# A change to a kernel

A Trainium2 kernel in raw Bass. Each change is traced through the code before it is run; then its result is given, and at the end why.

## The inputs

From the reference program:

~~~python
D_MODEL = 1024
BATCH = 1
SEQ = 1024
DEPTH = 1
DEC_BATCH = 8
DEC_SEQ = 1
PAST_LEN = 8192
PAGE_SIZE = 128
D_CONV = D_MODEL // 2
CONV_W = 31
D_GMLP = D_MODEL // 2
GMLP_HEADS = 8
GMLP_HEAD_DIM = D_GMLP // GMLP_HEADS
CHUNK = 128
IN_W = 2 * D_CONV + 2 * D_GMLP + 2 * D_MODEL
PEER_HEADS = 8
N_KEYS = 128
N_EXPERTS = N_KEYS * N_KEYS
D_KEY = 256
TOPK = 16
PEER_BLOCK = 128
EPS = 1e-6
kernel_name = "hybrid_conv_gmlp_peer_adaln_step"
_drawn_inputs = setup_inputs
def setup_inputs(seed: int = 0) -> dict:
    key = jax.random.key(seed)
    ks = jax.random.split(key, 32)
    def nrm(k, shape, scale):
        return scale * jax.random.normal(k, shape, jnp.float32)
    L = DEPTH
    return {
        "x_prompt": nrm(ks[0], (BATCH, SEQ, D_MODEL), 1.0),
        "x_sample": nrm(ks[1], (DEC_BATCH, DEC_SEQ, D_MODEL), 1.0),
        "state_conv": nrm(ks[2], (DEPTH, DEC_BATCH, CONV_W - 1, D_CONV), 0.5),
        "c_prompt": nrm(ks[3], (BATCH, D_MODEL), 1.0),
        "c_sample": nrm(ks[4], (DEC_BATCH, D_MODEL), 1.0),
        "w_ada": nrm(ks[5], (L, D_MODEL, 6 * D_MODEL), 0.5 * D_MODEL ** -0.5),
        "b_ada": nrm(ks[6], (L, 6 * D_MODEL), 0.02),
        "g_mix": 1.0 + nrm(ks[7], (L, D_MODEL), 0.05),
        "w_in": nrm(ks[8], (L, D_MODEL, IN_W), D_MODEL ** -0.5),
        "w_dw": nrm(ks[9], (L, CONV_W, D_CONV), CONV_W ** -0.5),
        "b_dw": nrm(ks[10], (L, D_CONV), 0.02),
        "g_cn": 1.0 + nrm(ks[11], (L, D_CONV), 0.05),
        "b_cn": nrm(ks[12], (L, D_CONV), 0.02),
        "w_conv_out": nrm(ks[13], (L, D_CONV, D_MODEL), D_CONV ** -0.5),
        "g_v": 1.0 + nrm(ks[14], (L, D_GMLP), 0.05),
        "b_v": nrm(ks[15], (L, D_GMLP), 0.02),
        "w_s": nrm(ks[16], (L, GMLP_HEADS, CHUNK, CHUNK), CHUNK ** -0.5),
        "b_s": 1.0 + nrm(ks[17], (L, GMLP_HEADS, CHUNK), 0.1),
        "w_gmlp_out": nrm(ks[18], (L, D_GMLP, D_MODEL), D_GMLP ** -0.5),
        "w_out": nrm(ks[19], (L, D_MODEL, D_MODEL), D_MODEL ** -0.5),
        "g_ffn": 1.0 + nrm(ks[20], (L, D_MODEL), 0.05),
        "w_q": nrm(ks[21], (L, D_MODEL, PEER_HEADS * D_KEY), D_MODEL ** -0.5),
        "k1": nrm(ks[22], (L, N_KEYS, D_KEY // 2), (D_KEY // 2) ** -0.5),
        "k2": nrm(ks[23], (L, N_KEYS, D_KEY // 2), (D_KEY // 2) ** -0.5),
        "u_tab": nrm(ks[24], (L, N_EXPERTS, D_MODEL), D_MODEL ** -0.5),
        "v_tab": nrm(ks[25], (L, N_EXPERTS, D_MODEL), (PEER_HEADS * TOPK) ** -0.5),
        "g_final": 1.0 + nrm(ks[26], (D_MODEL,), 0.05),
    }
def setup_inputs(seed=0):
    import zlib
    import numpy as np
    out = dict(_drawn_inputs(seed))
    spreads = {}
    factors = {'b_dw': 8.0,
     'g_cn': 8.0,
     'b_cn': 8.0,
     'b_v': 2.855,
     'b_s': 3.538,
     'g_ffn': 8.0,
     'w_q': 4.125,
     'k1': 4.097,
     'k2': 4.193,
     'u_tab': 4.589,
     'v_tab': 4.108}
    for name, (base, spread) in spreads.items():
        noise = np.random.default_rng([zlib.crc32(name.encode()), seed]).standard_normal(out[name].shape)
        drawn = base * np.exp(spread * noise) if base else spread * noise
        out[name] = __import__('jax').numpy.asarray(drawn.astype(out[name].dtype))
    for name, factor in factors.items():
        out[name] = (out[name] * factor).astype(out[name].dtype)
    return out
~~~

## The kernel

This version passes the check below. Parts that the changes do not touch are left out, as marked.

~~~python
from contextlib import ExitStack
import numpy as np
import concourse.bass as bass
from concourse import mybir
D = 1024
NP = 1024
NS = 8
NT = NP + NS
P = 128
KC = D // P
DC = 512
CC = DC // P
W = 31
NB = NP // P
NBT = NB + 1
H = 8
HD = 64
NCH = 2 * H
TOP = 16
NKEY = 128
EPS = 1e-6
ROWS = [16, 8, 5, 4, 3, 2, 2, 2] + [1] * 8
NC = sum(ROWS)
LOW = -3.0e38
NSLOT = H * TOP
# ... lines 26 to 38 stand in the diff
NQ = P // QUAD
PAIRS = NSLOT * P // (2 * P)
HALF = PAIRS // 2
SPAIRS = NS // 2
# ... lines 43 to 51 stand in the diff
def totals(g):
    nb, ng = g.nb, g.ng
    out = {}
    for names, n in (("sum_sq xs_ready xT_mm nT_done", 2 * nb), ("mean_sq root", 2),
                     ("gate_mm lin_mm sig_a a_done u_mm u_done", CC * ng), ("sig_y y_done", CC),
                     ("v_mm v_stat v_root v_done sg_mm sg_done t2b_mm n2_done sm_diff sm_exp routes", nb),
# ... lines 58 to 63 left out
    for _ in range(n):
        yield
def place(at):
    if SAMPLE_AT <= at < SAMPLE_AT + SPAIRS:
        return None, 0, at - SAMPLE_AT
    at -= SPAIRS if at >= SAMPLE_AT else 0
    return at // PAIRS, at % PAIRS // HALF, at % HALF
def half_start(h):
    return HALF * h + (SPAIRS if h >= 2 * (NB - 1) else 0)
def buffer_plan():
    plan, uses, newest = [], [0] * ROWS_2, [None] * ROWS_2
    for at in range(NPAIRS):
        tiles = []
        for _ in range(2):
# ... lines 78 to 84 left out
PLAN = buffer_plan()
def build(nc, t):
# ... lines 87 to 89 left out
    with ctx:
        def sb(name, shape, dt=f32):
            return ctx.enter_context(nc.sbuf_tensor(name, shape, dt))
        def part(area, at, *shape):
            names = "abc"[:len(shape)]
            spec = "p (%s) -> p %s" % (" ".join(names), " ".join(names))
            return area[:, at:at + int(np.prod(shape))].rearrange(spec, **dict(zip(names, shape)))
        big = sb("big", [P, 6 * 2 * D + KC * GX])
# ... lines 98 to 124 stand in the diff
        sgt = part(w1, 1024, CC, P)
        rbc = w1[:, 2048:2048 + GX]
        xs = part(w1, 0, 2, D)
        qbuf = part(w1, 0, 2, GX)
        qs = part(w1, 2 * GX, NCH, NS)
        rep_s = part(w1, 2 * GX + NCH * NS, 4, NKEY)
# ... lines 131 to 135 left out
        gt1_b = part(arena, CC * AW, 1, D)[:, 0, :]
        gt1_c = w2[:, 0:D]
# ... lines 138 to 141 left out
        gate = sb("gate", [P, 4, NQ, QUAD])
        gate_n = sb("gate_n", [P, NSLOT])
        sigc = gate[:, 0, :, :].rearrange("p a b -> p (a b)")[:, 0:KC * (1 + NS)].rearrange("p (k n) -> p k n", k=KC)
        wd = sb("wd", [P, 8, QUAD])
        mask = sb("mask", [P, QUAD])
# ... lines 147 to 149 left out
        eye8 = sb("eye8", [P, NS, NS])
# ... lines 151 to 169 left out
        gel = sb("gel", [P, 8])
        idxs = sb("idxs", [P, NS], u32)
        gsT = sb("gsT", [P, NS])
        sT = sb("sT", [P, 2, 32])
        wmask = sb("wmask", [P, NS, NS])
# ... lines 175 to 184 stand in the diff
            return ps[:, b:b + 2, :].rearrange("p b n -> p (b n)")
        def pair(i):
            return 2 + 2 * (i % 3)
        group_names = """sum_sq mean_sq root xs_ready xT_mm nT_done gate_mm lin_mm sig_a a_done
            u_mm u_done v_mm v_stat v_root v_done sg_mm sg_done conv gb_mm ob_mm sig_b mb_done mean_mm yc sq_act
            var_mm std_act yn_done sig_y y_done ga_mm oa_mm sig_g m_done wo_mm x1_done gt_mm gt_done t2b_mm n2_done
            q_mm q_done s_mm s_done sm_diff sm_exp routes tables""".split()
        S = {n: ctx.enter_context(nc.semaphore(n)) for n in group_names}
        S |= {f"{n}{g}": ctx.enter_context(nc.semaphore(f"{n}{g}")) for n in ("x_in", "out_x1") for g in range(1, LAST + 1)}
# ... lines 194 to 198 left out
        s_piece = [ctx.enter_context(nc.semaphore(f"piece{i}")) for i in range(RING_1)]
# ... lines 200 to 202 left out
        def group(n, blocks, tg, xn, tables):
# ... lines 204 to 208 left out
            g.np = g.nf * P
            g.S = {k: S[k] for k in group_names}
            g.S |= {k: S[f"{k}{n}"] for k in ("x_in", "out_x1")}
            g.base = {}
            for ahead in GROUPS:
                g.base = {k: g.base.get(k, 0) + v for k, v in totals(ahead).items()}
# ... lines 215 to 232 stand in the diff
            i = b - group_of(b).blocks[0]
            return slice(i * P, i * P + width(b))
        w_in, pieces, first_piece = t["w_in"], [], {}
        ada_piece = []
        def ada_pieces(lo, hi):
            for i in range(lo, hi):
# ... lines 239 to 264 left out
        def piece(n):
# ... lines 266 to 268 left out
        for n in range(len(pieces)):
            slot = n % (RING_1 if n < first_piece[2] else RING)
            ahead = last_user.get(slot)
            slot_of.append(slot)
            user_ahead.append(ahead)
            turn_of.append(0 if ahead is None else turn_of[ahead] + 1)
            last_user[slot] = n
        def home(n):
            slot = slot_of[n]
            if slot < RING:
                return wring[:, slot * PIECE:(slot + 1) * PIECE]
# ... lines 280 to 318 stand in the diff
                n, count = front_steps[at]
                ahead = min(count, 1 + int(share * count))
                for _ in range(ahead):
                    next(fronts[n], None)
                finish(at)
                for _ in range(count - ahead):
                    next(fronts[n], None)
                if n and at == last_step[n]:
# ... lines 327 to 340 stand in the diff
        @block.sync
        def _(sp):
            for name, dst in (("cT", cT[:, :, 0:1 + NS]), ("bada", bada[:]), ("gmix", gmix[:]), ("gffn", gffn[:])):
                sp.dma_start(dst, t[name]).then_inc(S["c_in"], 16)
            sp.dma_start(xn1[:, 0, :], t["x"][0:P, :]).then_inc(S["x_in1"], 16)
            def load(n):
                kind, src, col, _, _ = pieces[n]
                if user_ahead[n] is not None:
                    done, count = pieces[user_ahead[n]][3:]
                    sp.wait_ge(done, count)
                sp.dma_start(home(n), src[col]).then_inc(s_piece[slot_of[n]], 16)
            for n in range(4):
                load(n)
            sp.dma_start(wdw[:], t["w_dw"]).then_inc(S["small_in"], 16)
            sp.dma_start(cvec[:], t["cvec"]).then_inc(S["small_in"], 16)
            sp.dma_start(keys[:], t["keys"]).then_inc(S["small_in"], 16)
            sp.dma_start(wsT, t["wsT"]).then_inc(S["small_in"], 16)
            for c in range(CC):
                sp.dma_start(full_s[:, c, :, 0:W - 1], t["state_T"][:, c, :, :]).then_inc(S["small_in"], 16)
            for h in range(H):
                at = slice(HD * (h % 2), HD * (h % 2) + HD)
                sp.dma_start(bs[at, h // 2, :], t["b_s"][h:h + 1, :].broadcast_to([HD, P])).then_inc(S["small_in"], 16)
                sp.dma_start(w00[at, h // 2:h // 2 + 1], t["w_s00"][h:h + 1, :].broadcast_to([HD, 1])
                             ).then_inc(S["small_in"], 16)
            for i, name in enumerate(("g_v", "b_v")):
                sp.dma_start(rowv[:, i, :], t[name].broadcast_to([P, DC])).then_inc(S["small_in"], 16)
            def spill(g):
                sp.wait_ge(*g.to("x1_done", 4 * g.nb))
                for b in g.blocks:
                    w = width(b)
                    sp.dma_start(t["x1_rows"][b * P:b * P + w, :], g.xn[0:w, b - g.blocks[0], :]).then_inc(g.S["out_x1"], 16)
            def with_spill(n, g):
# ... lines 373 to 415 stand in the diff
                w = width(b)
                sp.dma_start(x1_again(b)[0:w, :], t["x1_rows"][b * P:b * P + w, :]).then_inc(S["x1_back"], 16)
            sp.dma_start(gfin, t["g_final"].broadcast_to([P, D])).then_inc(S["gfin_in"], 16)
            for n, b in enumerate(finals):
                w = width(b)
                sp.wait_ge(S["y_ready"], n + 1)
                sp.dma_start(t["out_y"][b * P:b * P + w, :], x1_again(b)[0:w, :]).then_inc(S["out_y"], 16)
            sp.wait_ge(S["out_y"], 16 * NBT)
        @block.tensor
        def _(pe):
# ... lines 426 to 428 left out
            def ada_turn(n):
                pe.wait_ge(S["ada_row"], n + 1)
                for j in range(2):
                    at = (2 * n + j) * (1 + NS)
                    mm = mmul(ps[:, 1, at:at + 1 + NS], mod_rows[:, (2 * n + j) * P:(2 * n + j + 1) * P],
                              mask[:, 0:1 + NS], start=True, stop=True)
                mm.then_inc(S["adaT_mm"], 1)
            def ada(lo, hi):
                for i in range(lo, hi):
# ... lines 438 to 440 left out
                    for n in range(KC):
                        q, c = n % NQ, 2 * (n % NQ) + n // NQ
                        mm = mmul(ps[QUAD * q:QUAD * (q + 1), 7 * (i % 2), 0:256], cT[:, c, :],
                                  piece(ada_piece[i])[:, c, :], start=(n < NQ), stop=(n >= NQ))
                    mm.then_inc(S["ada_mm"], 1)
# ... lines 446 to 452 left out
            def front(g):
                s, tg, ng, nb = g.S, g.tg, g.ng, g.nb
                n = first_piece[g.n]
                def tiles(n, col, gi, out, done, src=nT, k=KC):
                    for c in range(k):
                        mm = mmul(out, piece(n)[:, c, col:col + P], src[:, c, gi * tg:(gi + 1) * tg],
# ... lines 459 to 463 left out
                def norm(turn):
                    yield from gap(nb + 7)
                    for i, b in enumerate(g.blocks):
# ... lines 467 to 470 left out
                        for c in range(KC):
                            mm = nc.tensor.transpose(bank2(pair(i))[:, c * P:c * P + w], xs[0:w, i % 2, c * P:(c + 1) * P],
# ... lines 473 to 504 left out
                for i, b in enumerate(g.blocks):
                    for half in range(2):
                        for c in range(KC):
                            mm = mmul(ps[0:width(b), 2 + i % 6, half * 256:(half + 1) * 256], nT[:, c, cols(b)],
# ... lines 509 to 520 left out
                for i, b in enumerate(g.blocks):
                    if i >= 3:
                        pe.wait_ge(*g.to("sg_done", i - 2))
                    for c in range(CC):
                        if b < NB:
                            mm = mmul(bank2(pair(i))[:, 256 * c:256 * (c + 1)], v_tm[:, i, c * P:(c + 1) * P],
# ... lines 527 to 608 left out
                for i, b in enumerate(g.blocks):
# ... lines 610 to 612 left out
                    for c in range(KC):
                        mm = nc.tensor.transpose(bank2(pair(i))[0:w, c * P:(c + 1) * P], nT[:, c, cols(b)], ident[:])
# ... lines 615 to 618 left out
                for ch in range(NCH + 3):
# ... lines 620 to 625 left out
                            yield from tiles(n + ch // 2, (ch % 2) * P, gi, ps[:, 2 + 2 * (ch % 2) + gi, 0:tg], s["q_mm"])
                    else:
                        yield from gap(2 * ng)
                    if ch >= 2 and ch - 2 < NCH:
# ... lines 630 to 633 left out
                        for i in range(g.nf):
                            mm = mmul(ps[:, 6 + k % 2, i * P:(i + 1) * P], qbuf[:, k % 2, i * P:(i + 1) * P],
# ... lines 636 to 639 left out
                if g.n == LAST:
                    pe.wait_ge(*g.to("q_done", NCH))
                    for ch in range(NCH):
                        mm = mmul(ps[0:NS, 2 + ch // 4, (ch % 4) * P:(ch % 4 + 1) * P], qs[:, ch, :], keys[:, ch % 2, :],
# ... lines 644 to 646 left out
                    for c in range(KC):
                        mm = nc.tensor.transpose(bank2(6)[0:NS, c * P:(c + 1) * P], mod[:, 5 * KC + c, 1:1 + NS], ident[:])
# ... lines 649 to 652 left out
            def value(at):
                b, half, m = place(at)
                rows = [row(tile[0]) for tile in PLAN[at]]
                pe.wait_ge(S["weights"], at + 1)
                if b is None:
                    if m == 0:
                        pe.wait_ge(S["acc_read"], 2 * (NB - 1) - 1)
                    for k in (2 * m, 2 * m + 1):
                        for h in range(2):
                            mm = mmul(ps[QUAD * h:QUAD * h + NS, 0, :], wmask[:, k, :],
                                      rows[k % 2][:, D + 512 * h:D + 512 * (h + 1)],
                                      start=(k == 0), stop=(k == NS - 1))
                else:
# ... lines 666 to 669 left out
                    for h in range(2):
                        for jj in range(2):
                            j = 2 * h + jj
                            mm = mmul(ps[QUAD * j:QUAD * (j + 1), half, :], wd[:, 2 * (at % 4) + jj, :],
# ... lines 674 to 676 left out
            def sample_x(k):
                if k >= 3:
                    pe.wait_ge(S["dots"], SAMPLE_AT + (k - 3) // 2 + 1)
                for half in range(2):
                    mm = mmul(ps[:, pair(k) + half, :], ident[0:NS, k:k + 1].broadcast_to([NS, P]),
# ... lines 682 to 684 left out
            def begin(at):
                b, _, m = place(at)
# ... lines 687 to 692 left out
        def _(act_):
            ac = nc.scalar.activation
            k_ = [0]
            act_.wait_ge(S["c_in"], 64)
            ac(sigc, cT[:, :, 0:1 + NS], ACT.Sigmoid).then_inc(S["sigmoid_c"], 1)
# ... lines 698 to 702 left out
            def replicate(h, c):
                b, half = h // 2, h % 2
                j, q = 2 * half + c // NQ, c % NQ
                if c == 0:
                    g = group_of(b)
                    act_.wait_ge(*g.to("n2_done", b - g.blocks[0] + 1))
                    if h >= 2:
                        act_.wait_ge(S["dots"], half_start(h - 2) + HALF)
# ... lines 711 to 714 left out
            def front(g):
                s, tg, ng, nb = g.S, g.tg, g.ng, g.nb
                if g.n >= 2:
                    yield from gap(2)
                def norm(turn):
# ... lines 720 to 733 stand in the diff
                    act_.wait_ge(*g.to("mean_sq", turn + 1))
                    lo, hi = g.blocks[0], g.blocks[-1] + 1
                    ac(stat[:, 1, lo:hi], stat[:, 0, lo:hi], ACT.Sqrt).then_inc(s["root"], 1)
                    if g.n == 1 and turn == 0:
                        ada_rows(0, 8)
                    yield from gap(5 + 2 * nb)
                if g.n >= 2:
                    act_.wait_ge(*before[g.n].to("q_mm", NCH * before[g.n].ng))
                    act_.wait_ge(*before[g.n].to("t2b_mm", before[g.n].nb))
                yield from norm(0)
                yield from gap(5)
                for i in range(CC * ng):
                    yield from gap(3)
                    act_.wait_ge(*g.to("gate_mm", i + 1))
                    if i >= 2:
                        act_.wait_ge(*g.to("a_done", i - 1))
# ... lines 750 to 752 left out
                    ac(sig[:, i % 2, 0:tg], ps[:, pair(i), 0:tg], ACT.Tanh, scale=0.5).then_inc(S["act_chain"], 1)
                    act_.wait_ge(S["act_chain"], k_[0])
                    ac(sig[:, i % 2, 0:tg], sig[:, i % 2, 0:tg], ACT.Copy, scale=0.5, bias=0.5).then_inc(s["sig_a"], 1)
                    yield
                yield from gap(5)
                if g.n >= 2:
                    act_.wait_ge(*before[g.n].to("routes", before[g.n].nb))
                for i in range(CC * ng):
# ... lines 761 to 763 left out
                    ac(uT[:, c, gi * tg:(gi + 1) * tg], ps[:, 2 + i % 6, 0:tg], ACT.Copy).then_inc(s["u_done"], 1)
# ... lines 765 to 833 left out
                for ch in range(NCH + 3):
                    yield from gap(2 * ng - 1)
                    if ch < NCH:
                        act_.wait_ge(*g.to("q_mm", ng * (ch + 1)))
# ... lines 838 to 850 left out
                if g.n == LAST:
                    act_.wait_ge(*g.to("gt_mm", 2))
                    act_.wait_ge(*g.to("x1_done", 4 * nb))
                    ac(gts, bank2(6)[0:NS, :], ACT.Copy).then_inc(s["gt_done"], 1)
# ... lines 855 to 857 left out
            def numerators(g):
                for turn, i in enumerate(g.order):
                    act_.wait_ge(*g.to("sm_diff", turn + 1))
                    ac(gate_n[:], gate_n[:], ACT.Exp).then_inc(g.S["sm_exp"], 1)
                    yield
            for g in GROUPS:
                g.numerators = numerators(g)
            for _ in front(G1):
# ... lines 866 to 873 stand in the diff
                act_.wait_ge(S["x2_done"], n + 1)
                if n >= 2:
                    act_.wait_ge(S["fin_sq"], n - 1)
                ac(part(w2, 0, 2, D)[0:w, n % 2, :], x1_again(b)[0:w, :], ACT.Square, accum_out=stat[0:w, 0, n:n + 1]
                   ).then_inc(S["fin_sq"], 1)
# ... lines 879 to 885 stand in the diff
                if at in exps:
# ... lines 887 to 896 stand in the diff
            root(2, NB, NBT)
        @block.gpsimd
        def _(pool):
            gp = nc.gpsimd
# ... lines 901 to 906 left out
            gp.memset(eye8[:], 0.0).then_inc(S["pool_chain"], 1)
# ... lines 908 to 913 left out
            gp.affine_select(out=wsT, in_=wsT, compare_op=ALU.is_ge, fill=0.0, base=0,
                             pattern=[[0, H], [1, P]], channel_multiplier=-1).then_inc(S["masked"], 1)
# ... lines 916 to 918 left out
            for at in range(NPAIRS):
                b, half, m = place(at)
                if b == 0 and half == 0 and m % 8 == 0:
                    pool.wait_ge(S["first_ids"], m // 8 + 1)
                elif b is None and m == 0:
                    pool.wait_ge(S["idxs_ready"], 1)
                elif m == 0 and half == 0 and b > 0:
# ... lines 926 to 935 stand in the diff
                        pool.wait_ge(S["rows_used"], earlier + 1)
                    if b is None:
                        fetch(r, idxs[:, 2 * m + jj:2 * m + jj + 1])
                    else:
                        fetch(r, eid[:, b % 4, 2 * half + jj, m:m + 1])
        @block.vector
        def _(dve):
# ... lines 943 to 959 left out
            v.tensor_tensor(cT[:, :, 0:1 + NS], cT[:, :, 0:1 + NS], sigc, ALU.mult).then_inc(S["silu"], 1)
            def modulation(lo, hi, turn):
                dve.wait_ge(S["adaT_mm"], hi // 2)
# ... lines 963 to 970 left out
            def front(g):
                s, tg, ng, nb = g.S, g.tg, g.ng, g.nb
                lo, hi = g.blocks[0], g.blocks[-1] + 1
                if g.n >= 2:
                    yield from gap(4)
                def norm(turn):
                    scale, shift = ((scale1, 0), (scale2, 3))[turn]
# ... lines 978 to 1237 left out
                for a in range(9):
                    n_ = ROWS[a] if a < 8 else 8
                    def first(x):
# ... lines 1241 to 1259 left out
            def route(g, turn):
# ... lines 1261 to 1302 left out
                dve.wait_ge(*g.to("sm_exp", turn + 1))
# ... lines 1304 to 1310 left out
                last.then_inc(s["routes"], 1)
                dve.wait_ge(*g.to("routes", turn + 1))
# ... lines 1313 to 1315 left out
            def dots(at):
                b, half, m = place(at)
                if b is not None and m == 0:
                    dve.wait_ge(S["xr_ready"], 2 * b + half + 1)
                for jj in range(2):
                    r, turn, _ = PLAN[at][jj]
                    x = xr[:, 2 * half + jj, :]
                    dve.wait_ge(s_row[r], 16 * (turn + 1))
                    if b is None:
                        dve.wait_ge(S["xb_mm"], 2 * m + jj + 1)
                        x = bank2(pair(2 * m + jj))
                    c = 2 * (at % 4) + jj
                    last = v.scalar_tensor_tensor(out=row(r)[:, 0:D], in0=row(r)[:, 0:D], scalar=1.0, in1=x,
                                                  op0=ALU.mult, op1=ALU.mult, accum_out=act[:, c:c + 1])
                last.then_inc(S["dots"], 1)
# ... lines 1331 to 1347 stand in the diff
            def take_acc(n):
                dve.wait_ge(S["rows_used"], ends[n] + 1)
                for h in range(2):
                    part_ = slice(512 * h, 512 * (h + 1))
                    if n == 2 * (NB - 1):
                        out, acc, by = xn2[0:NS, SB, part_], ps[QUAD * h:QUAD * h + NS, 0, :], gts[:, part_]
                    else:
                        b, half = (n - (n > 2 * (NB - 1))) // 2, (n - (n > 2 * (NB - 1))) % 2
# ... lines 1356 to 1366 left out
            def mean_squares(turn, lo, hi):
                dve.wait_ge(S["fin_sq"], hi)
                v.tensor_scalar(stat[:, 0, lo:hi], stat[:, 0, lo:hi], 1.0 / D, EPS, ALU.mult, ALU.add
                                ).then_inc(S["fin_ms"], 1)
            def y(n):
                b = finals[n]
                w = width(b)
                v.scalar_tensor_tensor(out=x1_again(b)[0:w, :], in0=x1_again(b)[0:w, :], scalar=stat[0:w, 2, n:n + 1],
                                       in1=gfin[0:w, :], op0=ALU.mult, op1=ALU.mult).then_inc(S["y_ready"], 1)
            def early_norm():
                dve.wait_ge(S["x1_back"], 16 * NBT)
# ... lines 1378 to 1392 left out
            def to_slots():
# ... lines 1394 to 1396 left out
                    last = v.transpose(sT[at, 1, :], gate_n[0:32, at])
                link(last)
                link(v.tensor_copy(gsT[:], sT[:, 1, 0:NS]))
                v.tensor_copy(idxs[:], sT[:, 0, 0:NS]).then_inc(S["idxs_ready"], 1)
# ... lines 1401 to 1418 stand in the diff
            take_acc(2 * NB)
            dve.wait_ge(S["acc_read"], 2 * NB + 1)
            x2(NB)
            mean_squares(2, NB, NBT)
# ... lines 1423 to 1481 left out
~~~

## The check

Each version is built for the chip and then run in the instruction-level simulator with its race detector on. The run must end, and the outputs must be finite and agree with the reference within bounds. A version can fail by a data race, a semaphore race, a deadlock, NaN or inf, wrong values, a read of memory that it has not written, or a refusal by the build. The simulator fills memory that was never written with NaN and refuses most reads of bytes that still belong to an earlier tile.

## Change 1, to the kernel above

~~~diff
--- before.py
+++ after.py
@@ -26,13 +26,15 @@
 RING = 3
 RING_1 = 7
 PIECE = 2048
-STARTS = [0, 1, 3, 6]
+STARTS = [0, 2, 5]
 NB1 = STARTS[-1]
 NBL = NBT - NB1
 SB = NBL - 1
 GT = (NBL - 1) * P + NS
-GX = 3 * P
-AGAIN = 3
+NBG = max(b - a for a, b in zip(STARTS, STARTS[1:]))
+NBM = max(NBG, NBL)
+GX = max(NBG * P, GT)
+AW = max(NBG, NBL - 1) * P + W - 1
 ROWS_1, ROWS_2 = 7, 10
 LAST = len(STARTS)
 QUAD = 32
@@ -43,9 +45,10 @@
 NPAIRS = NB * PAIRS + SPAIRS
 SAMPLE_AT = (NB - 1) * PAIRS
 ROUTE_PIECES = 10
-HEAVY = 3
-FRONT_AT = {2: (0, PAIRS - 4), 3: (PAIRS, 3 * PAIRS - 4), 4: (3 * PAIRS + 12, 5 * PAIRS - 8)}
-WIDE_AT = 5 * PAIRS
+NORM_STEP = 2
+WIDE_AT = NB1 * PAIRS
+PE_BASE, DVE_BASE = 1.6, 3.0
+ROUTE_LOADS = [1.6, 1.6, 3.9, 3.6, 5.5, 5.5, 5.5, 8.4, 0.7, 3.5]
 class Group:
     def to(self, name, n):
         return self.S[name], self.base.get(name, 0) + n
@@ -98,27 +101,29 @@
         nT = part(big, 6 * 2 * D, KC, GX)
         mod_rows = big[:, 0:6 * D]
         gt1_a = big[:, 6 * D:7 * D]
-        sq_a = part(big, 7 * D, 1, D)
-        row7 = sb("row7", [P, 2 * D])
-        mbuf = sb("mbuf", [P, 3200])
+        squares = part(big, 6 * 2 * D, KC * GX // D, D)
+        more_rows = sb("more_rows", [P, (ROWS_1 - 6) * 2 * D]) if ROWS_1 > 6 else None
+        tables_at = 2 * NBG * H * NC
+        mbuf_size = max(KC * GX, tables_at + NBG * H * TOP + H * NC, NBL * H * TOP + H * NC + 2 * TOP * NC)
+        mbuf = sb("mbuf", [P, mbuf_size])
         mT = part(mbuf, 0, KC, GX)
         wring = sb("wring", [P, RING * PIECE])
-        AW = GX + W - 1
-        arena = sb("arena", [P, CC * AW + 3 * D + 2 * TOP * NC])
+        arena_size = max(CC * (AW + 2 * GX) + NBM * DC, CC * AW + NBL * D + 2 * TOP * NC)
+        arena = sb("arena", [P, arena_size])
         aT = part(arena, 0, CC, AW)
         yT = part(arena, CC * AW, CC, GX)
-        v_tm = part(arena, CC * (AW + GX), 3, DC)
-        uT = part(arena, CC * (AW + GX) + 3 * DC, CC, GX)
+        v_tm = part(arena, CC * (AW + GX), NBM, DC)
+        uT = part(arena, CC * (AW + GX) + NBM * DC, CC, GX)
         ysq = part(arena, CC * (AW + GX), CC, GX)
         x_first = part(arena, CC * AW, NBL, D)
-        eq = part(arena, CC * AW + 3 * D, 2, TOP, NC)
-        xn2 = part(arena, CC * AW + 3 * D + 2 * TOP * NC - NBL * D, NBL, D)
+        eq = part(arena, arena_size - 2 * TOP * NC, 2, TOP, NC)
+        xn2 = part(arena, arena_size - NBL * D, NBL, D)
         xn1 = sb("xn1", [P, NB1, D])
         xr = sb("xr", [P, NQ, D])
-        v16 = part(arena, 0, 3, NCH, TOP)
-        i16f = part(arena, 3 * NCH * TOP, 3, NCH, TOP)
+        v16 = part(arena, 0, NBM, NCH, TOP)
+        i16f = part(arena, NBM * NCH * TOP, NBM, NCH, TOP)
         i16 = i16f.bitcast(u32)
-        rep = part(arena, 6 * NCH * TOP, 4, NKEY)
+        rep = part(arena, 2 * NBM * NCH * TOP, 4, NKEY)
         w1 = sb("w1", [P, 3 * D])
         sig, prod = part(w1, 0, 2, 512), part(w1, 1024, 2, 512)
         conv_s = w1[:, 2048:2048 + CC * NS * W].rearrange("p (c s k) -> p c s k", c=CC, s=NS)
@@ -175,10 +180,10 @@
         def row(r):
             if r < 6:
                 return big[:, r * 2 * D:(r + 1) * 2 * D]
-            if r == 6:
-                return row7[:]
-            if r == 7:
-                return big[:, 12 * D:14 * D]
+            if r < ROWS_1:
+                return more_rows[:, (r - 6) * 2 * D:(r - 5) * 2 * D]
+            if r < 8:
+                return big[:, (12 + 2 * (r - ROWS_1)) * D:(14 + 2 * (r - ROWS_1)) * D]
             return w1[:, 0:2 * D] if r == 8 else arena[:, 0:2 * D]
         ps = ctx.enter_context(nc.psum_tensor("ps", [P, 8, 512], f32))
         def bank2(b):
@@ -215,18 +220,18 @@
             g.order = list(range(g.nb)) if n < LAST else [*range(SB - 1), SB, SB - 1]
             g.cand = part(tables, 0, g.nb * H, NC)
             g.cid = part(tables, g.nb * H * NC, g.nb * H, NC)
-            g.posf = part(mbuf, 2400, g.nb * H, TOP) if n < LAST else part(mbuf, 0, g.nb * H, TOP)
-            g.crep = part(mbuf, 2400 + 384, H, NC) if n < LAST else part(mbuf, 384, H, NC)
-            g.eq = eq if n < LAST else part(mbuf, 800, 2, TOP, NC)
-            g.gt1 = (gt1_a, gt1_b, gt1_b, gt1_c)[n - 1]
+            g.posf = part(mbuf, tables_at, g.nb * H, TOP) if n < LAST else part(mbuf, 0, g.nb * H, TOP)
+            g.crep = part(mbuf, tables_at + NBG * H * TOP, H, NC) if n < LAST else part(mbuf, NBL * H * TOP, H, NC)
+            g.eq = eq if n < LAST else part(mbuf, NBL * H * TOP + H * NC, 2, TOP, NC)
+            g.gt1 = gt1_a if n == 1 else gt1_b if n < LAST else gt1_c
             return g
         GROUPS = []
         for n in range(1, LAST):
             blocks = list(range(STARTS[n - 1], STARTS[n]))
             GROUPS.append(group(n, blocks, len(blocks) * P, xn1[:, blocks[0]:blocks[-1] + 1, :], mbuf))
         GROUPS.append(group(LAST, list(range(NB1, NBT)), GT, xn2, wring))
-        G1, G2, G3, G4 = GROUPS
-        before = {2: G1, 3: G2, 4: G3}
+        G1, GL = GROUPS[0], GROUPS[-1]
+        before = {g.n: GROUPS[g.n - 2] for g in GROUPS[1:]}
         def group_of(b):
             return GROUPS[max(i for i in range(LAST) if STARTS[i] <= b)]
         def cols(b):
@@ -280,39 +285,66 @@
             if slot < RING + 2:
                 return big[:, (8 + 2 * (slot - RING)) * D:(10 + 2 * (slot - RING)) * D]
             return xr[:, 2 * (slot - RING - 2):2 * (slot - RING - 1), :].rearrange("p a b -> p (a b)")
-        def norm_steps(g):
-            yield from [1] * (g.nb + 7)
-            yield from [2] * (2 * g.nb)
-        def front_weights(g):
-            for work, idle in ((4 * CC * g.ng, 5), (2 * CC * g.ng, 5), (4 * g.nb, 12), (2 * g.nb, 5),
-                               (3 * KC * g.ng, 5), (2 * g.ng, 17), (3 * KC * g.ng, 7), (8 * g.nb, 3)):
-                if work == 4 * CC * g.ng:
-                    yield from norm_steps(g)
-                    yield from [1] * 5
-                yield from [HEAVY] * work
-                yield from [1] * idle
-            yield from norm_steps(g)
-            yield from [1] * 5
-            yield from [HEAVY] * (2 * g.nb)
-            yield from [1] * 3
-            yield from [HEAVY] * (NCH * (2 * g.ng + 1))
-            yield from [1] * (2 * g.ng + 1) * 3
-            yield from [1] * 4 + [2] * (28 if g.n == LAST else 20)
+        def norm_loads(g):
+            yield from [(0.1, 0.1)] * (g.nb + 7)
+            yield from [(1.5, 2.0)] * (2 * g.nb)
+        def front_loads(g):
+            tg, nb = g.tg, g.nb
+            mm, op, tap = 4 * max(0.4, 0.0021 * tg), 0.15 + 0.0007 * tg, (0.3 + 0.0012 * g.np) * taps_per_step[g.n]
+            light = (0.1, 0.1)
+            head = [*norm_loads(g), *[light] * 5, *[(mm, op / 4)] * (4 * CC), *[light] * 5]
+            steps = head + [(mm, tap)] * (2 * CC) + [light] * 5
+            steps += [(2.2, tap / 2 + 0.7)] * (4 * nb) + [(0.1, 0.5)] * 12 + [(0.8, tap + 0.9)] * (2 * nb) + [light] * 5
+            steps += [(mm, tap + op / 3)] * (3 * KC) + [light] * 5 + [(0.2, 0.6)] * 19
+            steps += [(mm, 2 * op / 3)] * (3 * KC) + [light] * 7 + [(2.2, 0.43)] * (8 * nb) + [light] * 3
+            steps += [*norm_loads(g), *[light] * 5, *[(1.4, 0.1)] * (2 * nb), *[light] * 3]
+            top = 1.7 * g.nf / 3
+            steps += [(2 * mm / 3, 0.1)] * 9 + [(2 * mm / 3, top)] * (3 * (NCH - 3)) + [(0.1, top)] * 9 + [light] * 4
+            if g.n == LAST:
+                steps += [(0.1, 2.2)] * 8
+            return steps + [(0.1, 0.6)] * 9 + [(0.1, d) for d in ROUTE_LOADS] + [light], len(head)
+        def place_steps(loads, head, pieces, lo, hi, pace):
+            pe_room, dve_room = pace - PE_BASE, pace - DVE_BASE
+            pe, dve, at, done, out = 0.0, 0.0, 0, 0, {}
+            for pair_ in range(lo, hi):
+                pe, dve = min(pe + pe_room, 2 * pe_room), min(dve + dve_room, 2 * dve_room)
+                first, limit = at, len(loads) if done == len(pieces) else head - 8
+                piece = done < len(pieces) and dve > 0
+                if piece:
+                    dve -= pieces[done]
+                    done += 1
+                while at < limit and pe > 0 and dve > 0:
+                    pe, dve, at = pe - loads[at][0], dve - loads[at][1], at + 1
+                out[pair_] = (at - first, piece)
+            return out if at == len(loads) and done == len(pieces) else None
+        def later_turns(g):
+            return [(g, turn) for turn in range(1, g.nb)]
         def spread_front():
-            steps = [(None, 0)] * NPAIRS
+            steps, pieces = [(None, 0)] * NPAIRS, []
             for g in GROUPS[1:]:
-                lo, hi = FRONT_AT[g.n]
-                weights = list(front_weights(g))
-                total, spent, at = sum(weights), 0, 0
-                for pair_ in range(lo, hi):
-                    first = at
-                    while at < len(weights) and spent < total * (pair_ + 1 - lo) / (hi - lo):
-                        spent += weights[at]
-                        at += 1
-                    steps[pair_] = (g.n, at - first)
-            return steps
-        front_steps = spread_front()
-        last_step = {n: hi - 1 for n, (_, hi) in FRONT_AT.items()}
+                lo, hi = PAIRS * STARTS[g.n - 2], PAIRS * STARTS[g.n - 1] - (4 if g.n < LAST else 8)
+                loads, head = front_loads(g)
+                routes = ROUTE_LOADS * len(later_turns(before[g.n]))
+                found, pace = None, 5.2
+                while found is None:
+                    pace += 0.05
+                    found = place_steps(loads, head, routes, lo, hi, pace)
+                for at, (count, piece) in found.items():
+                    steps[at] = (g.n, count)
+                    pieces += [at] if piece else []
+            rest = ROUTE_PIECES * (GL.nb - 1) + 1
+            each = (SAMPLE_AT - 8 - WIDE_AT) // rest
+            pieces += [WIDE_AT + each * i for i in range(rest)]
+            return steps, pieces
+        taps_per_step = {g.n: -(-CC * W // (2 * CC * g.ng + (4 * g.nb if g.n >= 2 else 0) + 3 * KC * g.ng))
+                         for g in GROUPS}
+        front_steps, route_pieces = spread_front()
+        last_step = {g.n: max(at for at in range(NPAIRS) if front_steps[at][0] == g.n) for g in GROUPS[1:]}
+        routing, first = [], 0
+        for g in GROUPS:
+            for _, turn in later_turns(g):
+                routing.append((g, turn, first))
+                first += ROUTE_PIECES + (g.blocks[g.order[turn]] == NB)
         def beside_peer(begin, finish, fronts, extra, share=0.0):
             for at in range(NPAIRS):
                 begin(at)
@@ -327,14 +359,14 @@
                     for _ in fronts[n]:
                         pass
                 extra(at)
-        taps_per_step = {g.n: -(-CC * W // (2 * CC * g.ng + (4 * g.nb if g.n >= 2 else 0) + 3 * KC * g.ng))
-                         for g in GROUPS}
-        routing = [(PAIRS, ROUTE_PIECES, G2, 1), (3 * PAIRS, ROUTE_PIECES, G3, 1),
-                   (3 * PAIRS + ROUTE_PIECES, ROUTE_PIECES, G3, 2), (5 * PAIRS, ROUTE_PIECES + 1, G4, 1),
-                   (6 * PAIRS, ROUTE_PIECES, G4, 2)]
+        homes = [mbuf[:, i * D:(i + 1) * D] for i in range(mbuf_size // D)] + [wring[:, i * D:(i + 1) * D] for i in range(6)]
+        if ROWS_1 == 8:
+            homes += [big[:, (12 + i) * D:(13 + i) * D] for i in range(KC * GX // D)]
+        elif len(homes) < NBT + 1:
+            homes.append(arena[:, 2 * D:3 * D])
         def x1_again(b):
-            return mbuf[:, b * D:(b + 1) * D] if b < AGAIN else wring[:, (b - AGAIN) * D:(b - AGAIN + 1) * D]
-        gfin = arena[:, 2 * D:3 * D]
+            return homes[b]
+        gfin = homes[NBT]
         finals = list(range(NB - 1)) + [NB, NB - 1]
         SMALL_IN = 16 * (4 + CC + 2 * H + 2)
         block = ctx.enter_context(nc.Block())
@@ -373,43 +405,44 @@
                 load(n)
                 if pieces[n][0] == "wq" and pieces[n - 1][0] == "wo":
                     spill(g)
+            def bring_x(g):
+                for b in g.blocks:
+                    sp.dma_start(xn1[:, b, :], t["x"][b * P:(b + 1) * P, :]).then_inc(g.S["x_in"], 16)
             for n in range(4, first_piece[2]):
                 with_spill(n, G1)
                 if n == 16:
-                    for b in G2.blocks:
-                        sp.dma_start(xn1[:, b, :], t["x"][b * P:(b + 1) * P, :]).then_inc(S["x_in2"], 16)
-            for n in range(first_piece[2], first_piece[3]):
-                if n == first_piece[2] + 4:
-                    for b in G3.blocks:
-                        sp.dma_start(xn1[:, b, :], t["x"][b * P:(b + 1) * P, :]).then_inc(S["x_in3"], 16)
-                with_spill(n, G2)
-            for n in range(first_piece[3], first_piece[4] + 3):
-                with_spill(n, G3)
-            sp.wait_ge(*G3.to("oa_mm", KC * G3.ng))
-            sp.wait_ge(*G3.to("s_done", NCH))
-            sp.wait_ge(*G3.to("sq_act", 1))
-            sp.wait_ge(*G3.to("tables", 1))
-            for b in G4.blocks:
+                    bring_x(GROUPS[1])
+            for g in GROUPS[1:-1]:
+                for n in range(first_piece[g.n], first_piece[g.n + 1] + (3 if g.n == LAST - 1 else 0)):
+                    if n == first_piece[g.n] + 4 and g.n < LAST - 1:
+                        bring_x(GROUPS[g.n])
+                    with_spill(n, g)
+            ahead = before[LAST]
+            sp.wait_ge(*ahead.to("oa_mm", KC * ahead.ng))
+            sp.wait_ge(*ahead.to("s_done", NCH))
+            sp.wait_ge(*ahead.to("sq_act", 1))
+            sp.wait_ge(*ahead.to("tables", 1))
+            for b in GL.blocks:
                 w = width(b)
-                sp.dma_start(x_first[0:w, b - NB1, :], t["x"][b * P:b * P + w, :]).then_inc(S["x_in4"], 16)
+                sp.dma_start(x_first[0:w, b - NB1, :], t["x"][b * P:b * P + w, :]).then_inc(GL.S["x_in"], 16)
             first_wo = max(n for n, p in enumerate(pieces) if p[0] == "wo") - 3
-            for n in range(first_piece[4] + 3, len(pieces)):
-                if n == first_piece[4] + 11:
-                    sp.wait_ge(*G4.to("a_done", CC * G4.ng))
-                    sp.dma_start(t["out_hist_p"], aT[:, :, G4.np:G4.np + W - 1]).then_inc(S["out_hist"], 16)
+            for n in range(first_piece[LAST] + 3, len(pieces)):
+                if n == first_piece[LAST] + 11:
+                    sp.wait_ge(*GL.to("a_done", CC * GL.ng))
+                    sp.dma_start(t["out_hist_p"], aT[:, :, GL.np:GL.np + W - 1]).then_inc(S["out_hist"], 16)
                     for c in range(CC):
                         sp.dma_start(t["out_hist_s"][:, c, :, :], full_s[:, c, :, 1:W]).then_inc(S["out_hist"], 16)
-                    sp.wait_ge(*G4.to("v_done", G4.nb))
+                    sp.wait_ge(*GL.to("v_done", GL.nb))
                     sp.dma_start(t["out_v"], v_tm[0:NS, SB, :]).then_inc(S["out_v"], 16)
                 if n == first_wo + 2:
-                    sp.wait_ge(*G4.to("oa_mm", KC * G4.ng))
+                    sp.wait_ge(*GL.to("oa_mm", KC * GL.ng))
                     sp.wait_ge(S["out_v"], 16)
-                    for b in G4.blocks:
+                    for b in GL.blocks:
                         w = width(b)
                         sp.dma_start(xn2[0:w, b - NB1, :], t["x"][b * P:b * P + w, :]).then_inc(S["x_again"], 16)
-                with_spill(n, G4)
+                with_spill(n, GL)
             sp.wait_ge(S["out_hist"], 16 * (1 + CC))
-            sp.wait_ge(*G4.to("routes", G4.nb))
+            sp.wait_ge(*GL.to("routes", GL.nb))
             for g in GROUPS:
                 sp.wait_ge(*g.to("out_x1", 16 * g.nb))
             for b in range(NBT):
@@ -720,14 +753,15 @@
                     for i, b in enumerate(g.blocks):
                         w = width(b)
                         x = (x_first if g.n == LAST and turn == 0 else g.xn)[0:w, i, :]
-                        out = sq_a[0:w, i, :] if g.n == 1 else part(big, 6 * 2 * D, 3, D)[0:w, i, :]
+                        n_sq = KC * GX // D
+                        out = squares[0:w, i % n_sq, :]
                         if i == 0:
                             act_.wait_ge(S["consts"], 1)
                             act_.wait_ge(*g.to("x_in", 16 * nb))
                             if turn == 1:
                                 act_.wait_ge(*g.to("x1_done", 4 * nb))
-                        if i == 4:
-                            act_.wait_ge(*g.to("sum_sq", turn * nb + 1))
+                        if i >= n_sq:
+                            act_.wait_ge(*g.to("sum_sq", turn * nb + i - n_sq + 1))
                         ac(out, x, ACT.Square, accum_out=stat[0:w, 0, b:b + 1]).then_inc(s["sum_sq"], 1)
                         yield
                     yield from gap(2)
@@ -866,8 +900,15 @@
                 pass
             def gelu(at):
                 c = 2 * (at % 4)
+                if at >= 4:
+                    act_.wait_ge(S["rows_used"], at - 3)
                 act_.wait_ge(S["dots"], at + 1)
-                ac(gel[:, c:c + 2], act[:, c:c + 2], ACT.Gelu).then_inc(S["gelu"], 1)
+                if place(at)[0] is None:
+                    last = ac(gel[:, c:c + 2], act[:, c:c + 2], ACT.Gelu)
+                else:
+                    for jj in range(2):
+                        last = ac(wd[:, c + jj, :], mask[:], ACT.Gelu, scale=act[:, c + jj:c + jj + 1])
+                last.then_inc(S["gelu"], 1)
             def square(n):
                 b = finals[n]
                 w = width(b)
@@ -879,7 +920,7 @@
             def root(turn, lo, hi):
                 act_.wait_ge(S["fin_ms"], turn)
                 ac(stat[:, 1, lo:hi], stat[:, 0, lo:hi], ACT.Sqrt).then_inc(S["fin_root"], 1)
-            exps = {start + 6: g for start, _, g, _ in routing}
+            exps = {route_pieces[first + 6]: g for g, _, first in routing}
             copies = {half_start(h - 1) + 20 + c: (h, c) for h in range(2, 2 * NB) for c in range(8)}
             last_block = half_start(2 * (NB - 1))
             def extra(at):
@@ -887,10 +928,10 @@
                     next(exps[at].numerators)
                 if at in copies:
                     replicate(*copies[at])
-                n = at - last_block - 4
-                if 0 <= n < NB:
-                    square(n)
-                if n == NB + 1:
+                n, rest = divmod(at - last_block - 1, NORM_STEP)
+                if rest == 0 and 3 <= n < NB + 3:
+                    square(n - 3)
+                if rest == 0 and n == NB + 4:
                     root(1, 0, NB)
             beside_peer(gelu, lambda at: None, {g.n: front(g) for g in GROUPS[1:]}, extra)
             square(NB)
@@ -926,10 +967,10 @@
                     g = group_of(b)
                     pool.wait_ge(*g.to("routes", b - g.blocks[0] + 1 if b < NB - 1 else g.nb))
                 if at == WIDE_AT:
-                    pool.wait_ge(*G4.to("q_mm", NCH * G4.ng))
+                    pool.wait_ge(*GL.to("q_mm", NCH * GL.ng))
                     pool.wait_ge(S["qs_mm"], 1)
-                    pool.wait_ge(*G4.to("gt_done", 2))
-                    pool.wait_ge(*G4.to("tables", 1))
+                    pool.wait_ge(*GL.to("gt_done", 2))
+                    pool.wait_ge(*GL.to("tables", 1))
                 for jj in range(2):
                     r, _, earlier = PLAN[at][jj]
                     if earlier is not None:
@@ -1331,17 +1372,15 @@
             def weigh(at):
                 b, half, m = place(at)
                 dve.wait_ge(S["gelu"], at + 1)
-                if at >= 4:
-                    dve.wait_ge(S["rows_used"], at - 3)
-                for jj in range(2):
-                    c = 2 * (at % 4) + jj
-                    if b is None:
+                c = 2 * (at % 4)
+                if b is None:
+                    for jj in range(2):
                         k = 2 * m + jj
-                        last = v.tensor_scalar(wmask[:, k, :], eye8[:, k, :], gel[:, c:c + 1], gsT[:, k:k + 1],
+                        last = v.tensor_scalar(wmask[:, k, :], eye8[:, k, :], gel[:, c + jj:c + jj + 1], gsT[:, k:k + 1],
                                                ALU.mult, ALU.mult)
-                    else:
-                        last = v.tensor_scalar(wd[:, c, :], mask[:], gel[:, c:c + 1],
-                                               gate[:, b % 4, 2 * half + jj, m:m + 1], ALU.mult, ALU.mult)
+                else:
+                    last = v.tensor_tensor(wd[:, c:c + 2, :], wd[:, c:c + 2, :],
+                                           gate[:, b % 4, 2 * half:2 * half + 2, m:m + 1].broadcast_to([P, 2, QUAD]), ALU.mult)
                 last.then_inc(S["weights"], 1)
             ends = [half_start(h) + HALF - 1 for h in range(2 * NB)]
             ends.insert(2 * (NB - 1), SAMPLE_AT + SPAIRS - 1)
@@ -1401,18 +1440,17 @@
                 dve.wait_ge(S["idxs_ready"], 1)
                 yield
             def later_routes():
-                for _, _, g, turn in routing:
+                for g, turn, _ in routing:
                     yield from route(g, turn)
                     if g.blocks[g.order[turn]] == NB:
                         yield from to_slots()
             routes, norms = later_routes(), early_norm()
             def extra(at):
-                for start, count, _, _ in routing:
-                    if start <= at < start + count:
-                        next(routes, None)
+                if at in route_pieces:
+                    next(routes, None)
                 if at - 2 in ends:
                     take_acc(ends.index(at - 2))
-                if at >= half_start(2 * (NB - 1)):
+                if at >= half_start(2 * (NB - 1)) and (at - half_start(2 * (NB - 1))) % NORM_STEP == 0:
                     next(norms, None)
             dve.wait_ge(S["mask_made"], 1)
             beside_peer(dots, weigh, {g.n: front(g) for g in GROUPS[1:]}, extra)
~~~

### Trace

1. Hunks in order.
 - Constants: `STARTS = [0, 2, 5]`, new `NBG`, `NBM`, `GX`, `AW`; `WIDE_AT`, `NORM_STEP` and the load figures.
 - SBUF layout: `squares`, `more_rows`, `mbuf`, `arena` views, `xn1`, `v16`, `i16f`, `rep`.
 - `row(r)`: rows 6 and 7 are named through `ROWS_1`.
 - `group`: `posf`, `crep`, `eq`, `gt1`; three groups, `G1` and `GL` named.
 - Schedule: `front_loads`, `place_steps`, `spread_front`, `routing`, `route_pieces`.
 - `homes`, `gfin`.
 - sync queue: `bring_x`, loops over the groups, semaphores `x_in`, `out_hist`, `out_v`, `x_again`.
 - ScalarE norm: squares go to `squares[0:w, i % n_sq, :]`, with a wait on `sum_sq`.
 - `gelu` writes `wd` and waits on `rows_used`; `exps`; `square` and `root` timing.
 - gpsimd: waits at `WIDE_AT` through `GL`.
 - `weigh`: one `tensor_tensor` for a prompt pair.
 - VectorE `extra`: `route_pieces`, `NORM_STEP`.

2. Constants. `NB1` = 5, `NBL` = 4, `SB` = 3, `GT` = 3*128 + 8 = 392, `NBG` = 3, `NBM` = 4, `GX` = 392, `AW` = 414, `LAST` = 3. The groups are blocks 0-1, 2-4 and 5-8. A 392-column fp32 output fits the 512 of one PSUM bank.

3. Layout. `NC` = 50.
 - `mbuf`: `tables_at` = 2400; `posf` runs 2400-2784 and `crep` 2784-3184; the size is max(3136, 3184, 2512) = 3184. For the last group `posf` is 0-512, `crep` 512-912, `eq` 912-2512. All fit.
 - `arena`: max(6840, 1656 + 4096 + 1600 = 7352) = 7352. `x_first` is 1656-5752 and `eq` 5752-7352, which touch without overlap. `xn2` is 3256-7352. `gfin` at 2048-3072 stays below it.
 - Space: `arena` grows by 1024 words, `xn1` shrinks by 1024, `big` grows by 64, `mbuf` shrinks by 16. Net growth is about 192 bytes a partition.

4. Could `eq` of an earlier group be overwritten by `uT` (5272-6840)? ScalarE waits `before[g.n].to("routes", before[g.n].nb)` ahead of the first `uT` write, and `place_steps` holds the front at `head - 8` until the route pieces are placed. Closed.

5. Rows and homes. `row(7)` is `big[:, 12D:14D]`, as before. `homes` has 3 places in `mbuf` and 6 in `wring`, and `arena[:, 2D:3D]` is appended because 9 < 10; `gfin = homes[9]` exists. Closed.

6. Step counts. `front_loads` lists the same number of steps as the old weights: for the tail of a middle group 9 + 39 + 9 + 4 + 20 = 57 + 24. One question is whether `replicate` for block 2, at pair 96 + 20 = 116, meets `n2_done` in time. By the load figures a pace near 6.5 fills 124 pairs, and about 36 pairs follow `n2_done`, so it falls near pair 87. Closed.

7. Route pieces. `GL` turns 1 to 3 need 10*3 + 1 = 31 pieces, each = 120 // 31 = 3, at pairs 320 to 410. Turn 1 is over at 347, before block 6 at pair 384; the sample's turn is over by 380, before 448. `exps` uses `first + 6` in the same list as VectorE. Closed.

8. The sync queue and the inputs of group 1. The only load of `x` ahead of the pieces is
 `sp.dma_start(xn1[:, 0, :], t["x"][0:P, :]).then_inc(S["x_in1"], 16)`.
 It brings block 0 and gives `x_in1` = 16. Then `bring_x(GROUPS[1])` at n == 16 loads blocks 2, 3 and 4 and increments `g.S["x_in"]`, which is `x_in2`. `bring_x(GROUPS[g.n])` in the next loop runs only for `g.n < LAST - 1`; for g.n = 2 that is 2 < 2, false. `GL` gets `x_first` with `x_in3`. So does anything load block 1, `xn1[:, 1, :]`? The sync program's loads are all printed, and none names it.

9. The wait that goes with it. In ScalarE's norm for `G1`, i == 0, turn 0:
 `act_.wait_ge(*g.to("x_in", 16 * nb))`.
 With `STARTS[1]` = 2, nb = 2 and the wait is for 32, plus any base. In the earlier version `G1` had nb = 1 and the single 16 sufficed. Could a left-out line on another queue add 16 to `x_in1`? Those lines are unchanged, and the earlier group had no second block in `G1`. The base can only raise the figure. `x_in1` stays at 16.

10. What is held up. ScalarE never issues the first `Square` of `G1`, so `sum_sq` stays at 0. `mean_sq` of turn 0 needs the sums, ScalarE's `root` comes after them in its own queue, and that queue is strict FIFO by the Trainium skill's PSUM page. `sigmoid_c` is issued before the front; `ada_rows(0, 8)` sits after `root` in `norm` and never runs. VectorE, TensorE and gpsimd then wait on `G1` work, and the sync queue stops where a ring slot's user never finishes or at `spill(g)` on `x1_done`. None of those paths leads back to another increment of `x_in1`.

11. Could a read of the unloaded `xn1[:, 1, :]` come first? Its first printed reader is the same ScalarE loop at i = 1, behind the wait; the transposes of `xs` follow `root`. No NaN is reached.

12. `squares` for group 1 now lies over `nT` (12D-15D). The `nT` writes follow the transposes, which follow `root`, which follows all the squares. For nb = 4, i = 3 reuses slot 0 behind `sum_sq` of turn*4 + 1. Closed.

13. `gelu` and `weigh`. ScalarE writes `wd` slot at % 4 after `rows_used` >= at - 3, so `value(at - 4)` has read it. `mask` is ordered through `dots`, which follows VectorE's `mask_made` wait. Gelu of mask times act gives 0 off the one-hot column. The `tensor_tensor` takes [P, 2, 32] with `gate` [P, 2, 1] broadcast to it, and m < 32 = `QUAD`. Legal and ordered.

14. `square` at `last_block` + 7 + 2n against VectorE's norm steps at +2k: the body of `early_norm` is left out, so whether `x2(n)` is early enough cannot be settled. It would come hundreds of pairs after the stop of step 9.

15. Weighing. The fault of steps 8 and 9 is certain on every schedule and is met ahead of the first `Square` of `G1`'s norm: a wait for 32 on a semaphore that gets only 16. The open point of step 14 lies far behind it. The forecast is a hang.

Verdict before the run: it deadlocks (chance of passing: 4 in 100).

### Result

The version deadlocked.

~~~text
DeadlockException: Deadlock detected!
simulate(): machine quiescent with 35 timeline(s) still parked — deadlock:
  core 0 I-12793: parked on SemWait { wait: SyncWait { sync_type: semaphore, id: 100, ant_name: Some("sum_sq"), wait_mode: sem_ge_imm, wait_value: Some(2), wait_reg: None }, receive_overhead_ns: 7 }
  core 0 I-411: parked on SemWait { wait: SyncWait { sync_type: semaphore, id: 163, ant_name: Some("ada_row"), wait_mode: sem_ge_imm, wait_value: Some(1), wait_reg: None }, receive_overhead_ns: 29 }
[cut]
~~~

## Trying a fix

Steps 8 to 10 found it. The `sum_sq` wait for 2 needs both blocks' squares, held at `x_in1` (16 of 32); the `ada_row` wait for 1 likely follows, as `ada_rows` comes after `root`. The message is cut after two of 35 lines.

~~~diff
--- before.py
+++ after.py
@@ -375,5 +375,6 @@
             for name, dst in (("cT", cT[:, :, 0:1 + NS]), ("bada", bada[:]), ("gmix", gmix[:]), ("gffn", gffn[:])):
                 sp.dma_start(dst, t[name]).then_inc(S["c_in"], 16)
-            sp.dma_start(xn1[:, 0, :], t["x"][0:P, :]).then_inc(S["x_in1"], 16)
+            for b in G1.blocks:
+                sp.dma_start(xn1[:, b, :], t["x"][b * P:(b + 1) * P, :]).then_inc(S["x_in1"], 16)
             def load(n):
                 kind, src, col, _, _ = pieces[n]
~~~

Blocks 0 and 1 each add 16 to `x_in1`, so the wait for 32 passes only when both rows of `xn1` have landed. No space is added, and `bring_x` fills other blocks. The risk lies behind the old stop: the new schedule, the enlarged arena views and the left-out body of `early_norm` have never run. A pass is somewhat likelier than a second fault. Chance of passing: 64 in 100.

The patched version passed the check.

The run confirms the cure: block 1 now lands and `x_in1` reaches 32; the patched version was not run on a chip. The patch gives up no part of the change and adds only the needed load. One phrase is false: the body of `early_norm` has run before, in the unchanged kernel; only its spacing by `NORM_STEP` is new. The forecast rightly calls that body left out.

## Why change 1 failed

The deciding rule comes from the code's own figures: a wait for at least 32 cannot end on a semaphore that is raised by 16 once. In the kernel before the change `STARTS[1]` was 1, so nb was 1 and the one load was enough. A chip would hang as well (not run); the Trainium skill's page on debugging hangs lists an unsatisfiable semaphore wait as a usual cause.

The trace in hindsight. The forecast of a hang was right. Steps 8 and 9 decided it, and both hold. Step 10 foretold that `sum_sq` stays at 0 and that `ada_rows(0, 8)` never runs, and both parked waits agree. Step 6 rested on an estimated pace and pair, and step 14 on the left-out body of `early_norm`. The patched version keeps both schedules unchanged, so its pass settles these two doubts for the simulator. It also agrees with the closures of steps 3 to 5, 7, 12 and 13. The first claim of step 6, equal step counts, holds for three blocks and for the tail it recounts, but not for every group: with `g.ng` at 1 the old test `work == 4 * CC * g.ng` is also true for `8 * g.nb` at two blocks and for `4 * g.nb` at four, and the old list then repeats the norm steps. The hang does not turn on this.

To carry over. When a change of group boundaries alters how many blocks a group holds, compare each wait scaled by the block count with the loads that raise that semaphore, above all a first load written out for a single block outside the loops.
